# A change to a kernel

A Trainium2 kernel in Tile for eight cores. Each change is traced through the code before it is run; then its result is given, and at the end why.

## The inputs

From the reference program:

~~~python
D_MODEL = 1024
BATCH = 1
SEQ = 256
DEPTH = 2
GRID_W = 64
CTX_LEN = 256
D_FF = 2816
FFN_RES = 0.5
N_MOD = 9
EPS = 1e-6
CONV_CH = 512
CONV_GROUPS = 8
CONV_WIDTH = 31
NA_HEADS = 8
NA_HEAD_DIM = 64
NA_WIDTH = NA_HEADS * NA_HEAD_DIM
NA_WIN_R = 8
NA_WIN_C = 16
EVEN_IN = 2 * CONV_CH + 3 * NA_WIDTH
MIX_WIDTH = CONV_CH + NA_WIDTH
SC_WIDTH = D_MODEL
SC_CONV = 3
N_EVEN = (DEPTH + 1) // 2
N_ODD = DEPTH // 2
kernel_name = "hybrid_conformer_natten_shortconv_dit"
_first_inputs = setup_float32
_narrow_inputs = setup_float32
~~~

The reference program's inputs, by name, type and shape, before any split over the cores:

~~~text
x: bfloat16 [1, 256, 1024]
c: bfloat16 [1, 1024]
ctx: bfloat16 [1, 256, 1024]
c_ctx: bfloat16 [1024]
w_mod: bfloat16 [2, 1024, 9216]
b_mod: bfloat16 [2, 9216]
norm_g: bfloat16 [2, 6, 1024]
ff1_w_gu: bfloat16 [2, 1024, 5632]
ff1_w_down: bfloat16 [2, 2816, 1024]
ff2_w_gu: bfloat16 [2, 1024, 5632]
ff2_w_down: bfloat16 [2, 2816, 1024]
ev_w_in: bfloat16 [1, 1024, 2560]
ev_w_out: bfloat16 [1, 1024, 1024]
ev_dw_w: bfloat16 [1, 31, 512]
ev_dw_b: bfloat16 [1, 512]
ev_ln_g: bfloat16 [1, 512]
ev_ln_b: bfloat16 [1, 512]
ev_rpb: bfloat16 [1, 8, 15, 31]
od_w_in: bfloat16 [1, 1024, 3072]
od_conv_w: bfloat16 [1, 3, 1024]
od_w_out: bfloat16 [1, 1024, 1024]
~~~

## The kernel

This version passes the check below. Lines that stand in the diff are not repeated here, as marked.

~~~python
import numpy as np
import ml_dtypes
from concourse import mybir
import concourse.bass as bass
RG = [list(range(8))]
BF = mybir.dt.bfloat16
F32 = mybir.dt.float32
I32 = mybir.dt.int32
ALU = mybir.AluOpType
ACTF = mybir.ActivationFunctionType
AX = mybir.AxisListType
EPS = 1e-6
ALL8 = ("core_a", "core_b", "hbm")
MAGIC = 1597374464.0
C2, C1, C0 = 0.38859636, -1.278046, 1.88943646
RK1, RK2 = C1 / C2, C0 / C2
MS = (128, 128, 96)
def input_shard_spec():
    return {
        "ff1_w_down": (None, ALL8, None),
        "ff2_w_down": (None, ALL8, None),
        "ev_dw_w": (None, None, ALL8),
        "ev_dw_b": (None, ALL8),
        "ev_ln_g": (None, ALL8),
        "ev_ln_b": (None, ALL8),
        "ev_rpb": (None, ALL8, None, None),
        "od_conv_w": (None, None, ALL8),
        "od_w_out": (None, ALL8, None),
    }
def _consts():
    ident = np.eye(128, dtype=np.float32)
    anti = np.zeros((128, 128), np.float32)
    for q in range(128):
        anti[(q // 64) * 64 + 63 - (q % 64), q] = 1.0
    cen = np.tile(np.eye(64, dtype=np.float32) - 1.0 / 64.0, (2, 1))
    mask = np.zeros((128, 4, 64), np.float32)
    for p in range(128):
        w = 63 - (p % 64)
        cs = min(max(w - 8, 0), 64 - 16)
        for wk in range(64):
            if not (cs <= wk < cs + 16):
                mask[p, :, wk] = -1e30
    eps = np.zeros((128, 16), np.float32)
    tot = 1024.0 * EPS
    base = np.float32(np.float32(tot / 128).astype(ml_dtypes.bfloat16))
    eps[:, :] = base
# ... lines 47 to 53 stand in the diff
    from contextlib import ExitStack
    es = ExitStack()
    with es:
        pool = es.enter_context(tc.sbuf_pool(name="sb", bufs=1))
        rot = es.enter_context(tc.sbuf_pool(name="rot", bufs=2))
        pp = es.enter_context(tc.psum_pool(name="pp", bufs=1))
        dram = es.enter_context(tc.tile_pool(name="dr", bufs=1, space=bass.MemoryType.DRAM))
        pid = nc.sync.partition_id()
        def load(out, in_):
            return nc.sync.dma_start(out=out, in_=in_)
        def mm(out, lhsT, rhs, start, stop):
# ... lines 65 to 154 stand in the diff
        def rsqrt(src, n, parts=128, tag="rs"):
            y0 = rot.tile([128, n], I32, name=tag + "y0", tag=tag + "y0", bufs=1 if n > 16 else 2)
            nc.vector.tensor_scalar(y0[0:parts], src.bitcast(I32), -0.5, MAGIC, op0=ALU.mult, op1=ALU.add)
            yf = y0[0:parts].bitcast(F32)
            t = rot.tile([128, n], F32, name=tag + "t", tag=tag + "t", bufs=1 if n > 16 else 2)
            TT(t[0:parts], yf, yf, ALU.mult)
            TT(t[0:parts], t[0:parts], src, ALU.mult)
            nc.vector.scalar_tensor_tensor(t[0:parts], t[0:parts], RK1, t[0:parts], op0=ALU.add, op1=ALU.mult)
# ... lines 163 to 188 stand in the diff
        def svec(m1, g, nm):
            v = pool.tile([128, 8], F32, name=nm)
            nc.vector.scalar_tensor_tensor(v[:], m1, 1.0, g, op0=ALU.add, op1=ALU.mult)
            nc.vector.tensor_scalar(v[:], v[:], 32.0 * C2, None, op0=ALU.mult)
            return v
        def avec(m2, g, f, nm):
            v = pool.tile([128, 8], F32, name=nm)
# ... lines 196 to 201 stand in the diff
            junk = rot.tile([128, 1024], BF, name="junk", tag="big")
            for a in range(2):
                nc.scalar.activation(junk[:], t[:, a, :], ACTF.Square, accum_out=ss[:, a:a + 1])
            nc.vector.tensor_scalar(ss[:], ss[:], 1024.0 * EPS, None, op0=ALU.add)
            r = rsqrt(ss[:], 2, tag="rs0")
# ... lines 207 to 215 stand in the diff
                    nc.scalar.activation(h[:, k, :], ph[:], ACTF.Identity, bias=m0ev[:, 0, k, ci:ci + 1], scale=s0[:, k:k + 1])
# ... lines 217 to 223 stand in the diff
        for i, nm in enumerate(("x", "c")):
            for h in range(2):
                X[nm, h] = rot.tile([128, 8, 16], F32, name=f"X{nm}{h}", tag=f"X{nm}{h}")
                nc.vector.tensor_copy(X[nm, h][:], pso[:, :, i * 32 + h * 16:i * 32 + h * 16 + 16])
        def ffn(rhs, W, st):
            gu, dn = W
            hid = rot.tile([128, 3, 128], BF, name="hid", tag="hid", bufs=3)
            for i in range(3):
                M = MS[i]
                ps = pp.tile([128, 2, 128], F32, name="gups", tag="gu", bufs=3)
                for g in range(2):
                    for k in range(8):
                        mm(ps[0:M, g, :], gu[:, k, g * 352 + i * 128:g * 352 + i * 128 + M], rhs(k), k == 0, k == 7)
# ... lines 237 to 260 stand in the diff
            return r.unsqueeze(1).to_broadcast([128, 8, 16])
        def sumsq_rsqrt(sq):
            S = pp.tile([128, 16], F32, name="S", tag="S")
            mm(S[:], ones, epsr, True, False)
# ... lines 265 to 326 stand in the diff
        gsc = pool.tile([64, 1], F32, name="gsc")
        nc.vector.tensor_scalar(gsc[:], lnv[:, 1:2], C2, None, op0=ALU.mult)
        for t in range(2):
            nc.gpsimd.tensor_tensor(brev[t][:].rearrange("p r w -> p (r w)"), brev[t][:].rearrange("p r w -> p (r w)"), wmask, op=ALU.add)
        kk = pool.tile([64, 512], BF, name="kk")
        qq = pool.tile([64, 256], BF, name="qq")
        vv = pool.tile([128, 4, 64], BF, name="vv")
        xg = pool.tile([128, 288], BF, name="xg")
# ... lines 335 to 341 stand in the diff
                for g in range(2):
                    for k in range(8):
                        mm(ps[:, g, :], evw[:, k, 2 * g:2 * g + 2, :].rearrange("p a b -> p (a b)"), rhs(k), k == 0, k == 7)
                sgt = rot.tile([64, 128], F32, name="sgt", tag="sgt")
                nc.scalar.activation(sgt[:], ps[64:128, 0, :], ACTF.Tanh, scale=0.5)
                glu = rot.tile([64, 128], F32, name="glu", tag="glu")
                nc.vector.scalar_tensor_tensor(glu[:], sgt[:], 1.0, ps[0:64, 0, :], op0=ALU.add, op1=ALU.mult)
                nc.vector.tensor_scalar(xg[0:64, 15 + h * 128:143 + h * 128], glu[:], 0.5, None, op0=ALU.mult)
                lo = 0 if h else 1
                nc.vector.tensor_scalar(xg[64:128, h * 128 + lo - 1:h * 128 + 127], glu[:, lo:128], 0.5, None, op0=ALU.mult)
                nc.scalar.mul(qq[:, h * 128:(h + 1) * 128], ps[0:64, 1, :], 0.125)
                nc.vector.tensor_copy(kk[:, h * 128:(h + 1) * 128], ps[64:128, 1, :])
            else:
                for k in range(8):
# ... lines 356 to 362 stand in the diff
        ymix = pool.tile([128, 256], BF, name="ymix")
        for t in range(2):
            Sp = pp.tile([128, 512], F32, name="Sp", tag="gu", bufs=3)
            mm(Sp[:], qq[:, t * 128:(t + 1) * 128], kk[:], True, False)
            mm(Sp[:, 0:256], anti, brev[t][:].rearrange("p r w -> p (r w)"), False, True)
            nm_ = rot.tile([128, 1], F32, name="nmax", tag="nmax")
            nc.vector.tensor_reduce(nm_[:], Sp[:], axis=AX.X, op=ALU.max, negate=True)
            P = rot.tile([128, 512], BF, name="P", tag="P")
            den = rot.tile([128, 1], F32, name="den", tag="den")
            nc.scalar.activation(P[:], Sp[:], ACTF.Exp, bias=nm_[:], accum_out=den[:])
            rd = rot.tile([128, 1], F32, name="rd", tag="rd")
# ... lines 374 to 380 stand in the diff
            nc.vector.tensor_copy(pt[:], PT[:])
            yb = pp.tile([128, 128], F32, name="yb", tag="Y")
            for kt in range(4):
                mm(yb[64:128, :], vv[:, kt, :], pt[:, kt, :], kt == 0, kt == 3)
            nc.scalar.copy(ymix[64:128, t * 128:(t + 1) * 128], yb[64:128, :])
        cvp = pp.tile([64, 256], F32, name="cvp", tag="gu", bufs=3)
        for j in range(16):
            mm(cvp[:], cw[:, j, :], xg[:, j:j + 256], j == 0, j == 15)
        d2 = pool.tile([64, 256], BF, name="d2")
        nc.scalar.activation(d2[:], cvp[:], ACTF.Square, bias=cb[:])
        dd = pool.tile([64, 256], F32, name="dd")
        nc.vector.tensor_scalar(dd[:], cvp[:], cb[:], None, op0=ALU.add)
        vp = pp.tile([64, 256], F32, name="vp", tag="gu", bufs=3)
        mm(vp[:], o64[0:64, :], d2[:], True, True)
        vs = pool.tile([64, 256], F32, name="vs")
        nc.vector.tensor_scalar(vs[:], vp[:], EPS, None, op0=ALU.add)
# ... lines 397 to 471 stand in the diff
            nc.vector.tensor_copy(ot[:, 0:512], po[:, 0:512])
            nc.scalar.copy(ot[:, 512:1024], po[:, 512:1024])
            nc.sync.dma_start(out=outs[0][0, h * 128:(h + 1) * 128, :], in_=ot[:])
~~~

## The check

Each version is built for the chip and then run in the instruction-level simulator with its race detector on. The run must end, and the outputs must be finite and agree with the reference within bounds. A version can fail by a data race, a semaphore race, a deadlock, NaN or inf, wrong values, a read of memory that it has not written, or a refusal by the build. The simulator fills memory that was never written with NaN and refuses most reads of bytes that still belong to an earlier tile. Tile gives a tile its slot at its first write; tiles of one tag take their slots in the order in which the code first writes them, while other ready work may be reordered; a deadlock over slots is found when the kernel is built. The race detector takes semaphore waits and drains, with what follows from them, as order. Queue order serves between TensorE's matmuls and transposes, except in the row-tile case below; on another engine it does not order a compute instruction's write after an earlier compute instruction's read, whatever the distance. It also counts as data races, when nothing orders them, two engines on one PSUM bank and 32-partition quadrant, reads included; two matmuls from different row tiles of one tiling mode into one bank and quadrant; and two Pool instructions in which different Q7 cores both read or both write the same 16 partitions, the cores being counted from each operand's start partition. A wait on an engine's compute instruction covers its earlier compute instructions. Most reads of SBUF or PSUM bytes last written under another tensor's name are refused, padding included.

## Change 1, to the kernel above

~~~diff
--- before.py
+++ after.py
@@ -47,7 +47,7 @@
     eps[127, :] = tot - 127.0 * float(base)
     ones = np.ones((128, 128), np.float32)
     o64 = np.full((128, 64), 1.0 / 64.0, np.float32)
-    return np.concatenate([ident, anti, ones, mask.reshape(128, 256), cen, o64, eps], axis=1)
+    return np.concatenate([ident, ones, anti, mask.reshape(128, 256), cen, o64, eps], axis=1)
 def kernel(tc, ins, outs):
     nc = tc.nc
     x_in, ctx_in = ins["x"], ins["ctx"]
@@ -65,90 +65,121 @@
             nc.tensor.matmul(out, lhsT, rhs, start=start, stop=stop)
         def TT(out, a, b, op):
             nc.vector.tensor_tensor(out, a, b, op=op)
+        class Lazy:
+            def __init__(self, *a, **k):
+                self.a, self.t = (a, k), None
+            def __getitem__(self, i):
+                if self.t is None:
+                    self.t = rot.tile(*self.a[0], **self.a[1])
+                return self.t[i]
+        DEP = mybir.DependencyInfo(mybir.DependencyClass.Sync, mybir.DependencyReason.DATA)
+        todo = []
+        def pump_to(left):
+            pump(len(todo) - left)
+        def pump(n, ev=None):
+            for _ in range(n):
+                if todo:
+                    ld = todo.pop(0)()
+                    if ev is not None:
+                        tc.add_manual_dep(ld.ins, ev.ins.name, DEP, reason="pace")
         cvals = _consts().astype(ml_dtypes.bfloat16)
         cdram = nc.inline_tensor(cvals, name="ctab")
         ctab = pool.tile([128, cvals.shape[1]], BF, name="ctab")
+        ctb2 = pool.tile([128, 256], BF, name="ctb2")
         cc_row = pool.tile([16, 128], BF, name="cc_row")
-        load(cc_row[0:8, :], ins["c"][0, :].rearrange("(t f) -> t f", t=8))
-        load(cc_row[8:16, :], ins["c_ctx"][:].rearrange("(t f) -> t f", t=8))
-        load(ctab[:], cdram[:, :])
+        nc.scalar.dma_start(out=cc_row[0:8, :], in_=ins["c"][0, :].rearrange("(t f) -> t f", t=8))
+        nc.scalar.dma_start(out=cc_row[8:16, :], in_=ins["c_ctx"][:].rearrange("(t f) -> t f", t=8))
+        load(ctb2[:], cdram[:, 0:256])
         o = 0
         def cut(n):
             nonlocal o
             a = ctab[:, o:o + n]
             o += n
             return a
-        ident, anti, ones, wmask, cen, o64, epsr = [cut(n) for n in (128, 128, 128, 256, 64, 64, 16)]
-        def wm_load(l, lo, n, nm):
-            t = rot.tile([128, 8, n], BF, name=nm, tag="wm0" if n == 256 else "wm", bufs=1)
+        _id, _on, anti, wmask, cen, o64, epsr = [cut(n) for n in (128, 128, 128, 256, 64, 64, 16)]
+        ident, ones = ctb2[:, 0:128], ctb2[:, 128:256]
+        def wm_tile(l, lo, n, nm):
+            t = Lazy([128, 8, n], BF, name=nm, tag="sh0" if n == 256 else "wm", bufs=1)
             b = pool.tile([1, n], BF, name=nm + "b")
-            load(t[:], ins["w_mod"][l, :, bass.ds(pid * n + lo, n)].rearrange("(k p) n -> p k n", p=128))
-            load(b[:], ins["b_mod"][l:l + 1, bass.ds(pid * n + lo, n)])
-            return t, b
-        wm0 = wm_load(0, 0, 256, "wm0")
+            src = ins["w_mod"][l].rearrange("(k p) n -> p k n", p=128)
+            def ld(ks):
+                return lambda: load(t[:, ks, :], src[:, ks, bass.ds(pid * n + lo, n)])
+            return (t, b), [lambda: load(b[:], ins["b_mod"][l:l + 1, bass.ds(pid * n + lo, n)])], ld
+        wm0, ldb, ld = wm_tile(0, 0, 256, "wm0")
+        ld(slice(0, 8))()
+        ldb[0]()
         xt = {}
+        tokt = Lazy([128, 2, 2, 1024], BF, name="tok", tag="sh1", bufs=1)
         for nm, src in (("x", x_in), ("c", ctx_in)):
-            t = pool.tile([128, 2, 1024], BF, name="tok_" + nm)
-            load(t[:], src[0, :, :].rearrange("(a p) n -> p a n", p=128))
+            t = tokt[:, len(xt)]
+            for a in range(2):
+                load(t[:, a, :], src[0, a * 128:(a + 1) * 128, :])
             xt[nm] = t
         gn = pool.tile([96, 128], BF, name="gn")
         load(gn[:], ins["norm_g"].rearrange("l j (t f) -> (l j t) f", f=128))
         def ffn_w(l, which):
-            gu = pool.tile([128, 8, 704], BF, name=f"gu{l}{which}")
+            gu = pool.tile([128, 8, 704], BF, name=f"gu{l}{which}") if (l, which) != (1, 2) else Lazy([128, 8, 704], BF, name="gu12", tag="sh1", bufs=1)
             dn = pool.tile([128, 3, 1024], BF, name=f"dn{l}{which}")
             src = ins[f"ff{which}_w_gu"][l].rearrange("(k p) n -> p k n", p=128)
-            for kh in range(2):
-                ks = slice(kh * 4, kh * 4 + 4)
-                load(gu[:, ks, 0:352], src[:, ks, bass.ds(pid * 352, 352)])
-                load(gu[:, ks, 352:704], src[:, ks, bass.ds(pid * 352 + 2816, 352)])
+            for g in range(2):
+                for kh in range(2):
+                    ks = slice(kh * 4, kh * 4 + 4)
+                    todo.append(lambda ks=ks, g=g: load(gu[:, ks, g * 352:g * 352 + 352], src[:, ks, bass.ds(pid * 352 + g * 2816, 352)]))
             dsrc = ins[f"ff{which}_w_down"][l]
-            load(dn[:, 0:2, :], dsrc[0:256, :].rearrange("(a p) n -> p a n", p=128))
-            load(dn[0:96, 2, :], dsrc[256:352, :])
+            todo.append(lambda: load(dn[:, 0:2, :], dsrc[0:256, :].rearrange("(a p) n -> p a n", p=128)))
+            todo.append(lambda: load(dn[0:96, 2, :], dsrc[256:352, :]))
             return gu, dn
         W01 = ffn_w(0, 1)
-        wm1 = wm_load(0, 2048, 896, "wm1")
+        wm1, ldb, ld = wm_tile(0, 2048, 896, "wm1")
+        todo += ldb + [ld(slice(2 * i, 2 * i + 2)) for i in range(4)]
         own = pool.tile([64, 1024], BF, name="own")
         for i, src in enumerate((x_in, ctx_in)):
             for h in range(2):
-                load(own[i * 32 + h * 16:i * 32 + h * 16 + 16, :], src[0, bass.ds(pid * 16 + h * 128, 16), :])
+                todo.append(lambda i=i, h=h, src=src: load(own[i * 32 + h * 16:i * 32 + h * 16 + 16, :], src[0, bass.ds(pid * 16 + h * 128, 16), :]))
+        todo.append(lambda: load(ctab[:], cdram[:, :]))
         evw = pool.tile([128, 8, 5, 64], BF, name="evw")
         esrc = ins["ev_w_in"][0].rearrange("(k p) n -> p k n", p=128)
         for j in range(5):
-            load(evw[:, :, j, :], esrc[:, :, bass.ds(pid * 64 + 512 * j, 64)])
+            todo.append(lambda j=j: load(evw[:, :, j, :], esrc[:, :, bass.ds(pid * 64 + 512 * j, 64)]))
         evo = pool.tile([128, 1024], BF, name="evo")
-        load(evo[0:64, :], ins["ev_w_out"][0, bass.ds(pid * 64, 64), :])
-        load(evo[64:128, :], ins["ev_w_out"][0, bass.ds(pid * 64 + 512, 64), :])
+        for j in range(2):
+            todo.append(lambda j=j: load(evo[64 * j:64 * j + 64, :], ins["ev_w_out"][0, bass.ds(pid * 64 + 512 * j, 64), :]))
         dww = pool.tile([16, 128], BF, name="dww")
         nc.gpsimd.memset(dww[:], 0.0)
-        load(dww[0:16, 0:64], ins["ev_dw_w"][0, 0:16, :])
-        load(dww[0:15, 64:128], ins["ev_dw_w"][0, 16:31, :])
+        todo.append(lambda: load(dww[0:16, 0:64], ins["ev_dw_w"][0, 0:16, :]))
+        todo.append(lambda: load(dww[0:15, 64:128], ins["ev_dw_w"][0, 16:31, :]))
         lnr = pool.tile([3, 64], BF, name="lnr")
-        load(lnr[0:1, :], ins["ev_dw_b"][:, :])
-        load(lnr[1:2, :], ins["ev_ln_g"][:, :])
-        load(lnr[2:3, :], ins["ev_ln_b"][:, :])
+        for i, nm in enumerate(("ev_dw_b", "ev_ln_g", "ev_ln_b")):
+            todo.append(lambda i=i, nm=nm: load(lnr[i:i + 1, :], ins[nm][:, :]))
         tp = pool.tile([15, 128], BF, name="tp")
         nc.gpsimd.memset(tp[:], 0.0)
-        load(tp[:, 48:79], ins["ev_rpb"][0, 0, :, :])
+        todo.append(lambda: load(tp[:, 48:79], ins["ev_rpb"][0, 0, :, :]))
         tpd = dram.tile([15, 128], BF, name="tpd")
-        load(tpd[:, :], tp[:])
+        todo.append(lambda: load(tpd[:, :], tp[:]))
         brev = [pool.tile([128, 4, 64], BF, name=f"brev{t}") for t in range(2)]
         for r in range(4):
             s = tpd[:, :]
             ap = bass.AP(s.tensor, s.offset + (7 - r) * 128, [[1, 64], [128, 4], [1, 64]])
-            load(brev[r // 2][(r % 2) * 64:(r % 2) * 64 + 64, :, :], ap)
+            todo.append(lambda r=r, ap=ap: load(brev[r // 2][(r % 2) * 64:(r % 2) * 64 + 64, :, :], ap))
+        ocw = pool.tile([3, 128], BF, name="ocw")
+        todo.append(lambda: load(ocw[:], ins["od_conv_w"][0, :, :]))
+        n_early = len(todo)
         W02 = ffn_w(0, 2)
-        wm2 = wm_load(1, 0, 1152, "wm2")
+        wm2, ldb, ld = wm_tile(1, 0, 1152, "wm2")
+        todo += ldb + [ld(slice(i, i + 1)) for i in range(8)]
+        n_wm2 = len(todo)
         W11 = ffn_w(1, 1)
-        odw = pool.tile([128, 8, 3, 128], BF, name="odw")
+        n_w11 = len(todo)
+        odw = Lazy([128, 8, 3, 128], BF, name="odw", tag="sh2", bufs=1)
         osrc = ins["od_w_in"][0].rearrange("(k p) n -> p k n", p=128)
         for j in range(3):
-            load(odw[:, :, j, :], osrc[:, :, bass.ds(pid * 128 + 1024 * j, 128)])
+            todo.append(lambda j=j: load(odw[:, :, j, :], osrc[:, :, bass.ds(pid * 128 + 1024 * j, 128)]))
         odo = pool.tile([128, 1024], BF, name="odo")
-        load(odo[:], ins["od_w_out"][0, :, :])
-        ocw = pool.tile([3, 128], BF, name="ocw")
-        load(ocw[:], ins["od_conv_w"][0, :, :])
+        todo.append(lambda: load(odo[:], ins["od_w_out"][0, :, :]))
+        n_od = len(todo)
         W12 = ffn_w(1, 2)
-        ps = pp.tile([128, 16], BF, name="ps_c", tag="misc")
+        n_wm2, n_w11, n_od = (len(todo) - i for i in (n_wm2, n_w11, n_od))
+        ps = pp.tile([128, 16], BF, name="ps_c", tag="Y")
         nc.tensor.transpose(ps[:], cc_row[:], ident[0:16, 0:16])
         sc = pool.tile([128, 2, 8], BF, name="sc")
         nc.scalar.activation(sc[:].rearrange("p c k -> p (c k)"), ps[:], ACTF.Silu)
@@ -163,26 +194,27 @@
             out = rot.tile([128, n], F32, name=tag + "o", tag=tag + "o", bufs=1 if n > 16 else 2)
             nc.vector.scalar_tensor_tensor(out[0:parts], t[0:parts], RK2, yf, op0=ALU.add, op1=ALU.mult)
             return out
-        def gather(out, in_, pattern, stream, kind):
+        def gather(out, in_, pattern, stream, kind, ev=None, n=0):
             with tc.collective(replica_groups=RG, shared_outs=[out], sems=1, stream=stream) as cc:
                 (recv,) = cc.sems
                 inc = cc.remote_dma_broadcast_einops(out, in_, remote_sem=recv, **{kind: pattern})
                 cc.wait_inc(recv, inc, acquire=[out])
-        def modvec(wm, n, nm, stream):
+            pump(n, ev)
+        def modvec(wm, n, nm, stream, npump=0):
             t, b = wm
             nch = n // 128
-            ps = pp.tile([128, nch, 2], F32, name="ps_" + nm, tag="misc")
+            ps = pp.tile([128, nch, 2], F32, name="ps_" + nm, tag="Y")
             for j in range(nch):
                 for k in range(8):
                     mm(ps[:, j, :], t[:, k, j * 128:(j + 1) * 128], sc[:, :, k], k == 0, False)
                 mm(ps[:, j, :], b[0:1, j * 128:(j + 1) * 128], ones[0:1, 0:2], False, True)
             s = pool.tile([128, nch, 2], F32, name="s_" + nm)
-            nc.vector.tensor_copy(s[:], ps[:])
+            evi = nc.vector.tensor_copy(s[:], ps[:])
             ev = pool.tile([128, 8, nch, 2], F32, name="e_" + nm)
-            gather(ev[:], s[:], "R p n c -> S p R n c", stream, "repeat")
+            gather(ev[:], s[:], "R p n c -> S p R n c", stream, "repeat", evi, npump)
             return ev[:].rearrange("p r n c -> p (r n) c").rearrange("p (k t) c -> p k t c", t=8)
-        m0ev = modvec(wm0, 256, "m0", "mod")
-        psg = pp.tile([128, 96], BF, name="ps_g", tag="misc")
+        m0ev = modvec(wm0, 256, "m0", "mod", n_early)
+        psg = pp.tile([128, 96], BF, name="ps_g", tag="Y")
         nc.tensor.transpose(psg[:], gn[:], ident[0:96, 0:96])
         gT = pool.tile([128, 12, 8], F32, name="gT")
         nc.vector.tensor_copy(gT[:].rearrange("p j t -> p (j t)"), psg[:])
@@ -196,6 +228,7 @@
             nc.vector.scalar_tensor_tensor(v[:], m2, 32.0 * C2 * f, g, op0=ALU.mult, op1=ALU.mult)
             return v
         hfirst = {}
+        h0t = Lazy([128, 2, 8, 256], BF, name="h0", tag="sh2", bufs=1)
         for ci, nm in enumerate(("x", "c")):
             t = xt[nm]
             ss = pool.tile([128, 2], F32, name="ss_" + nm)
@@ -207,9 +240,9 @@
             for a in range(2):
                 nc.vector.tensor_scalar(t[:, a, :], t[:, a, :], r[:, a:a + 1], None, op0=ALU.mult)
             s0 = svec(m0ev[:, 1, :, ci], gT[:, 0, :], "s0_" + nm)
-            h = pool.tile([128, 8, 256], BF, name="h0_" + nm)
+            h = h0t[:, ci]
             for k in range(8):
-                ph = pp.tile([128, 256], BF, name="ph", tag="dn", bufs=2)
+                ph = pp.tile([128, 256], BF, name="ph", tag="dn", bufs=3)
                 for a in range(2):
                     nc.tensor.transpose(ph[:, a * 128:(a + 1) * 128], t[:, a, k * 128:(k + 1) * 128], ident)
                 if k % 2:
@@ -217,7 +250,7 @@
                 else:
                     nc.vector.tensor_scalar(h[:, k, :], ph[:], s0[:, k:k + 1], m0ev[:, 0, k, ci:ci + 1], op0=ALU.mult, op1=ALU.add)
             hfirst[nm] = h
-        pso = pp.tile([128, 8, 64], BF, name="ps_own", tag="misc")
+        pso = pp.tile([128, 8, 64], BF, name="ps_own", tag="Y")
         for k in range(8):
             nc.tensor.transpose(pso[:, k, :], own[:, k * 128:(k + 1) * 128], ident[0:64, 0:64])
         X = {}
@@ -237,24 +270,26 @@
                 sg = rot.tile([128, 128], F32, name="sg", tag="sg", bufs=3)
                 nc.scalar.activation(sg[0:M], ps[0:M, 0, :], ACTF.Silu)
                 TT(hid[0:M, i, :], sg[0:M], ps[0:M, 1, :], ALU.mult)
-            return down(lambda i: hid[0:MS[i], i, :], lambda i, j: dn[0:MS[i], i, j * 128:(j + 1) * 128], 3, st)
-        def down(rhs, lhs, nk, st):
+            return down(lambda i: hid[0:MS[i], i, :], lambda i, j: dn[0:MS[i], i, j * 128:(j + 1) * 128], 3, st, 1)
+        def down(rhs, lhs, nk, st, n=0):
             snd = rot.tile([128, 8, 8, 16], BF, name="snd" + st, tag="snd" + st, bufs=2 if st in "AB" else 1)
-            for q in range(2):
-                ps = pp.tile([128, 4, 128], F32, name="dnps", tag="dn", bufs=2)
-                for j in range(4):
-                    for i in range(nk):
-                        mm(ps[:, j, :], lhs(i, q * 4 + j), rhs(i), i == 0, i == nk - 1)
-                o = snd[:, :, q * 4:(q + 1) * 4, :].rearrange("p d j t -> p j d t")
-                i_ = ps[:].rearrange("p j (d t) -> p j d t", t=16)
-                if q == 0:
-                    nc.scalar.copy(o, i_)
+            js = ((0, 1, 2), (3, 4, 5), (6, 7))
+            ps = [pp.tile([128, len(g), 128], F32, name="dnps", tag="dn", bufs=3) for g in js]
+            for part in ([list(range(nk - 1))] if nk > 1 else []) + [[nk - 1]]:
+                for g, p in zip(js, ps):
+                    for jj, j in enumerate(g):
+                        for i in part:
+                            mm(p[:, jj, :], lhs(i, j), rhs(i), i == 0 and (jj == 0 or nk == 1), i == nk - 1 and (jj == len(g) - 1 or nk == 1))
+            for gi, (g, p) in enumerate(zip(js, ps)):
+                o = snd[:, :, g[0]:g[-1] + 1, :].rearrange("p d j t -> p j d t")
+                i_ = p[:].rearrange("p j (d t) -> p j d t", t=16)
+                if gi % 2 == 0:
+                    evi = nc.scalar.copy(o, i_)
                 else:
-                    nc.vector.tensor_copy(o, i_)
+                    evi = nc.vector.tensor_copy(o, i_)
             rcv = rot.tile([128, 8, 128], BF, name="rcv" + st, tag="rcv" + st, bufs=2 if st in "AB" else 1)
-            gather(rcv[:], snd[:].rearrange("p d j t -> p d (j t)"), "R p S f -> S p R f", st, "rearrange")
+            gather(rcv[:], snd[:].rearrange("p d j t -> p d (j t)"), "R p S f -> S p R f", st, "rearrange", evi, n)
             return rcv
-        hvt = {}
         def bc_t(v):
             return v.unsqueeze(2).to_broadcast([128, 8, 16])
         def bc_k(r):
@@ -265,62 +300,125 @@
             for k in range(8):
                 mm(S[:], ones, sq[:, k, :], False, k == 7)
             return rsqrt(S[:], 16)
-        def post(rcv, key, a):
+        def newX(key):
+            return rot.tile([128, 8, 16], F32, name=f"X{key[0]}{key[1]}", tag=f"X{key[0]}{key[1]}")
+        def sumY(rcv):
             Y = pp.tile([128, 8, 16], F32, name="Y", tag="Y")
             for s in range(8):
                 mm(Y[:].rearrange("p k t -> p (k t)"), ident, rcv[:, s, :], s == 0, s == 7)
-            sq = rot.tile([128, 8, 16], BF, name="sq", tag="sq")
-            nc.scalar.activation(sq[:], Y[:], ACTF.Square)
-            Z = rot.tile([128, 8, 16], F32, name="Z", tag="Z")
+            return Y
+        def t16(nm, dt=F32):
+            return rot.tile([128, 8, 16], dt, name=nm, tag=nm)
+        def square(src):
+            sq = t16("sq", BF)
+            nc.scalar.activation(sq[:], src, ACTF.Square)
+            return sq
+        def post(rcv, key, a):
+            Y = sumY(rcv)
+            sq = square(Y[:])
+            Z = t16("Z")
             TT(Z[:], Y[:], bc_t(a[:]), ALU.mult)
             r = sumsq_rsqrt(sq)
             TT(Z[:], Z[:], bc_k(r[:]), ALU.mult)
-            Xn = rot.tile([128, 8, 16], F32, name=f"X{key[0]}{key[1]}", tag=f"X{key[0]}{key[1]}")
+            Xn = newX(key)
             TT(Xn[:], Z[:], X[key][:], ALU.add)
             X[key] = Xn
-        def pre(key, s, m0, st):
-            sq = rot.tile([128, 8, 16], BF, name="sq", tag="sq")
-            nc.scalar.activation(sq[:], X[key][:], ACTF.Square)
-            G = rot.tile([128, 8, 16], F32, name="G", tag="G")
+        def hv_tile(st):
+            return rot.tile([128, 8, 8, 16], BF, name="hv" + st, tag="hv" + st, bufs=2 if st in "AB" else 1)
+        def post_pre(rcv, key, a, s, m0, st, n=0):
+            post(rcv, key, a)
+            sq = square(X[key][:])
+            G = t16("G")
             TT(G[:], X[key][:], bc_t(s[:]), ALU.mult)
             r = sumsq_rsqrt(sq)
             TT(G[:], G[:], bc_k(r[:]), ALU.mult)
             hs = rot.tile([128, 8, 16], BF, name="hs" + st, tag="hs" + st)
-            TT(hs[:], G[:], bc_t(m0), ALU.add)
-            hv = rot.tile([128, 8, 8, 16], BF, name="hv" + st, tag="hv" + st, bufs=2 if st in "AB" else 1)
-            gather(hv[:].rearrange("p r k t -> p r (k t)"), hs[:].rearrange("p k t -> p (k t)"), "R p f -> S p R f", st, "repeat")
-            hvt[key] = hv
-            return lambda k: hv[:, :, k, :]
+            evi = nc.vector.tensor_tensor(hs[:], G[:], bc_t(m0), op=ALU.add)
+            hv = hv_tile(st)
+            gather(hv[:].rearrange("p r k t -> p r (k t)"), hs[:].rearrange("p k t -> p (k t)"), "R p f -> S p R f", st, "repeat", evi, n)
+            return hv
+        def post_send(rcv, key, a, s, sa, st, n=0):
+            Xs = t16("Xs")
+            TT(Xs[:], X[key][:], bc_t(s[:]), ALU.mult)
+            Y = sumY(rcv)
+            sq = square(Y[:])
+            Zs = t16("Zs")
+            TT(Zs[:], Y[:], bc_t(sa[:]), ALU.mult)
+            Z = t16("Z")
+            TT(Z[:], Y[:], bc_t(a[:]), ALU.mult)
+            r = sumsq_rsqrt(sq)
+            TT(Zs[:], Zs[:], bc_k(r[:]), ALU.mult)
+            hs = rot.tile([128, 8, 16], BF, name="hs" + st, tag="hs" + st)
+            evi = nc.vector.tensor_tensor(hs[:], Zs[:], Xs[:], op=ALU.add)
+            hv = hv_tile(st)
+            gather(hv[:].rearrange("p r k t -> p r (k t)"), hs[:].rearrange("p k t -> p (k t)"), "R p f -> S p R f", st, "repeat", evi, n)
+            TT(Z[:], Z[:], bc_k(r[:]), ALU.mult)
+            Xn = newX(key)
+            TT(Xn[:], Z[:], X[key][:], ALU.add)
+            X[key] = Xn
+            r2 = sumsq_rsqrt(square(Xn[:]))
+            rx = rot.tile([128, 8, 16], F32, name="rx" + st, tag="rx" + st)
+            gather(rx[:], r2[:], "R p f -> S p R f", "r" + st, "repeat")
+            return hv, rx[:].rearrange("p r t -> p (r t)")
+        def bias_cols(m0, lhs, ms, nm):
+            n = len(ms)
+            mb = pool.tile([128, 8], BF, name="mb_" + nm)
+            nc.vector.tensor_copy(mb[:], m0)
+            ps = pp.tile([128, n], F32, name="psb_" + nm, tag="S")
+            for i, M in enumerate(ms):
+                for k in range(8):
+                    mm(ps[0:M, i:i + 1], lhs(k, i), mb[:, k:k + 1], k == 0, k == 7)
+            out = pool.tile([128, n], F32, name="bc_" + nm)
+            for i, M in enumerate(ms):
+                nc.vector.tensor_copy(out[0:M, i:i + 1], ps[0:M, i:i + 1])
+            return out
+        def ffn_s(hv, rx, bias, W, st, n=0):
+            gu, dn = W
+            hid = rot.tile([128, 3, 128], BF, name="hid", tag="hid", bufs=3)
+            for i in range(3):
+                M = MS[i]
+                ps = pp.tile([128, 2, 128], F32, name="gups", tag="gu", bufs=3)
+                for g in range(2):
+                    for k in range(8):
+                        mm(ps[0:M, g, :], gu[:, k, g * 352 + i * 128:g * 352 + i * 128 + M], hv[:, :, k, :], k == 0, k == 7)
+                tg = rot.tile([128, 2, 128], F32, name="tg", tag="tg", bufs=2)
+                for g in range(2):
+                    TT(tg[0:M, g, :], ps[0:M, g, :], rx[0:M, :], ALU.mult)
+                sg = rot.tile([128, 128], F32, name="sg", tag="sg", bufs=3)
+                nc.scalar.activation(sg[0:M], tg[0:M, 0, :], ACTF.Silu, bias=bias[0:M, i:i + 1])
+                nc.vector.scalar_tensor_tensor(hid[0:M, i, :], tg[0:M, 1, :], bias[0:M, 3 + i:4 + i], sg[0:M], op0=ALU.add, op1=ALU.mult)
+            return down(lambda i: hid[0:MS[i], i, :], lambda i, j: dn[0:MS[i], i, j * 128:(j + 1) * 128], 3, st, n)
+        def ffn_bias(m0, W, nm):
+            return bias_cols(m0, lambda k, i: W[0][:, k, (i // 3) * 352 + (i % 3) * 128:(i // 3) * 352 + (i % 3) * 128 + MS[i % 3]], MS + MS, nm)
         ST = {("x", 0): "A", ("x", 1): "B", ("c", 0): "C", ("c", 1): "D"}
         LAT = [("x", 0), ("x", 1)]
         keys = LAT + [("c", 0), ("c", 1)]
+        hm = {}
         rcv = {}
+        m1ev = None
         for key in keys:
             h = hfirst[key[0]]
+            ci = 0 if key[0] == "x" else 1
             rcv[key] = ffn(lambda k, h=h, key=key: h[:, k, key[1] * 128:(key[1] + 1) * 128], W01, ST[key])
-            if key == ("x", 1):
+            if m1ev is None:
                 m1ev = modvec(wm1, 896, "m1", "mod")
-        a0 = {nm: avec(m1ev[:, 0, :, ci], gT[:, 1, :], 0.5, "a0" + nm) for ci, nm in enumerate("xc")}
-        s1 = {nm: svec(m1ev[:, 2, :, ci], gT[:, 2, :], "s1" + nm) for ci, nm in enumerate("xc")}
-        hm = {}
-        for key in keys:
-            ci = 0 if key[0] == "x" else 1
-            post(rcv[key], key, a0[key[0]])
-            hm[key] = pre(key, s1[key[0]], m1ev[:, 1, :, ci], ST[key])
-        psw = pp.tile([128, 16], BF, name="ps_w", tag="misc")
+                a0 = {nm: avec(m1ev[:, 0, :, ci], gT[:, 1, :], 0.5, "a0" + nm) for ci, nm in enumerate("xc")}
+                s1 = {nm: svec(m1ev[:, 2, :, ci], gT[:, 2, :], "s1" + nm) for ci, nm in enumerate("xc")}
+            hm[key] = post_pre(rcv[key], key, a0[key[0]], s1[key[0]], m1ev[:, 1, :, ci], ST[key], 1)
+        psw = pp.tile([128, 16], BF, name="ps_w", tag="Y")
         nc.tensor.transpose(psw[:], dww[:], ident[0:16, 0:16])
         wT = pool.tile([128, 16], F32, name="wT")
         nc.vector.tensor_copy(wT[:], psw[:])
         cw = pool.tile([128, 16, 64], BF, name="cw")
         for j in range(16):
             nc.gpsimd.tensor_scalar(cw[:, j, :], cen, wT[:, j:j + 1], None, op0=ALU.mult)
-        psl = pp.tile([64, 3], BF, name="ps_l", tag="misc")
+        psl = pp.tile([64, 3], BF, name="ps_l", tag="Y")
         nc.tensor.transpose(psl[:], lnr[:], ident[0:3, 0:3])
         lnb16 = pool.tile([64, 3], BF, name="lnb16")
         nc.vector.tensor_copy(lnb16[:], psl[:])
         lnv = pool.tile([64, 3], F32, name="lnv")
         nc.vector.tensor_copy(lnv[:], psl[:])
-        psb = pp.tile([64, 1], F32, name="ps_b", tag="misc")
+        psb = pp.tile([64, 1], F32, name="ps_b", tag="Y")
         mm(psb[:], cen[0:64, :], lnb16[:, 0:1], True, True)
         cb = pool.tile([64, 1], F32, name="cb")
         nc.vector.tensor_copy(cb[:], psb[:])
@@ -335,7 +433,8 @@
         nc.gpsimd.memset(xg[:], 0.0)
         for key in keys:
             h = key[1]
-            rhs = hm[key]
+            hv = hm[key]
+            rhs = lambda k, hv=hv: hv[:, :, k, :]
             lat = key[0] == "x"
             ps = pp.tile([128, 3, 128], F32, name="evps", tag="gu", bufs=3)
             if lat:
@@ -356,7 +455,7 @@
                     mm(ps[0:64, 1, :], evw[:, k, 3, :], rhs(k), k == 0, k == 7)
                 nc.vector.tensor_copy(kk[:, 256 + h * 128:256 + (h + 1) * 128], ps[0:64, 1, :])
             hc = rot.tile([128, 8, 8, 16], BF, name="hc", tag="big")
-            nc.vector.tensor_copy(hc[:].rearrange("p k r t -> p r k t"), hvt[key][:])
+            nc.vector.tensor_copy(hc[:].rearrange("p k r t -> p r k t"), hv[:])
             for k in range(8):
                 mm(ps[:, 2, 0:64], hc[:, k, :, :].rearrange("p r t -> p (r t)"), evw[:, k, 4, :], k == 0, k == 7)
             nc.scalar.copy(vv[:, (0 if lat else 2) + h, :], ps[:, 2, 0:64])
@@ -374,7 +473,7 @@
             nc.vector.reciprocal(rd[:], den[:])
             dg = rot.tile([128, 128], BF, name="dg", tag="dg")
             nc.vector.tensor_scalar(dg[:], ident, rd[:], None, op0=ALU.mult)
-            PT = pp.tile([128, 4, 128], F32, name="PT", tag="dn", bufs=2)
+            PT = pp.tile([128, 4, 128], F32, name="PT", tag="dn", bufs=3)
             for kt in range(4):
                 mm(PT[:, kt, :], P[:, kt * 128:(kt + 1) * 128], dg[:], True, True)
             pt = rot.tile([128, 4, 128], BF, name="pt", tag="pt")
@@ -397,75 +496,88 @@
         rv = rsqrt(vs[:], 256, parts=64, tag="rsc")
         TT(dd[:], dd[:], rv[0:64], ALU.mult)
         nc.scalar.activation(ymix[0:64, :], dd[:], ACTF.Silu, bias=lnv[:, 2:3], scale=gsc[:])
+        def mulvec(x, y, nm):
+            v = pool.tile([128, 8], F32, name=nm)
+            TT(v[:], x[:], y[:], ALU.mult)
+            return v
         a1 = avec(m1ev[:, 3, :, 0], gT[:, 3, :], 1.0, "a1")
         s2 = svec(m1ev[:, 5, :, 0], gT[:, 4, :], "s2")
+        sa1 = mulvec(a1, s2, "sa1")
         a2 = avec(m1ev[:, 6, :, 0], gT[:, 5, :], 0.5, "a2")
         for key in LAT:
             h = key[1]
-            rcv[key] = down(lambda i, h=h: ymix[:, h * 128:(h + 1) * 128], lambda i, j: evo[:, j * 128:(j + 1) * 128], 1, ST[key])
-        for key in LAT:
-            post(rcv[key], key, a1)
-            hm[key] = pre(key, s2, m1ev[:, 4, :, 0], ST[key])
-        m2ev = modvec(wm2, 1152, "m2", "mod")
-        L1 = {}
-        for k3 in range(3):
-            L1["s", k3] = svec(m2ev[:, 3 * k3 + 1, :, 0], gT[:, 6 + 2 * k3, :], f"ls{k3}")
-            L1["a", k3] = avec(m2ev[:, 3 * k3 + 2, :, 0], gT[:, 7 + 2 * k3, :], 1.0 if k3 == 1 else 0.5, f"la{k3}")
-        psc = pp.tile([128, 3], BF, name="ps_oc", tag="misc")
+            rcv[key] = down(lambda i, h=h: ymix[:, h * 128:(h + 1) * 128], lambda i, j: evo[:, j * 128:(j + 1) * 128], 1, ST[key], 2)
+            hm[key] = post_send(rcv[key], key, a1, s2, sa1, ST[key], 1)
+        b02 = ffn_bias(m1ev[:, 4, :, 0], W02, "f02")
+        psc = pp.tile([128, 3], BF, name="ps_oc", tag="Y")
         nc.tensor.transpose(psc[:], ocw[:], ident[0:3, 0:3])
         ocT = pool.tile([128, 3], F32, name="ocT")
         nc.vector.tensor_copy(ocT[:], psc[:])
         ocd = pool.tile([128, 3, 128], BF, name="ocd")
         for j in range(3):
             nc.gpsimd.tensor_scalar(ocd[:, j, :], ident, ocT[:, j:j + 1], None, op0=ALU.mult)
+        m2ev = None
+        L1 = {}
         for key in LAT:
-            rcv[key] = ffn(hm[key], W02, ST[key])
+            rcv[key] = ffn_s(*hm[key], b02, W02, ST[key], 1)
+            if m2ev is None:
+                pump_to(n_wm2)
+                m2ev = modvec(wm2, 1152, "m2", "mod")
+                for k3 in range(3):
+                    L1["s", k3] = svec(m2ev[:, 3 * k3 + 1, :, 0], gT[:, 6 + 2 * k3, :], f"ls{k3}")
+                    L1["a", k3] = avec(m2ev[:, 3 * k3 + 2, :, 0], gT[:, 7 + 2 * k3, :], 1.0 if k3 == 1 else 0.5, f"la{k3}")
+                sa2 = mulvec(a2, L1["s", 0], "sa2")
+                sa3 = mulvec(L1["a", 0], L1["s", 1], "sa3")
+                sa4 = mulvec(L1["a", 1], L1["s", 2], "sa4")
+            hm[key] = post_send(rcv[key], key, a2, L1["s", 0], sa2, ST[key], 2)
+        pump_to(n_w11)
+        b11 = ffn_bias(m2ev[:, 0, :, 0], W11, "f11")
         for key in LAT:
-            post(rcv[key], key, a2)
-            hm[key] = pre(key, L1["s", 0], m2ev[:, 0, :, 0], ST[key])
-        for key in LAT:
-            rcv[key] = ffn(hm[key], W11, ST[key])
-        for key in LAT:
-            post(rcv[key], key, L1["a", 0])
-            hm[key] = pre(key, L1["s", 1], m2ev[:, 3, :, 0], ST[key])
+            rcv[key] = ffn_s(*hm[key], b11, W11, ST[key], 2)
+            hm[key] = post_send(rcv[key], key, L1["a", 0], L1["s", 1], sa3, ST[key], 2)
+        pump_to(n_od)
+        bo = bias_cols(m2ev[:, 3, :, 0], lambda k, i: odw[:, k, i, :], (128, 128, 128), "od")
         cx = pool.tile([128, 258], BF, name="cx")
         nc.gpsimd.memset(cx[:], 0.0)
         bg = pool.tile([128, 256], F32, name="bg")
         for key in LAT:
             h = key[1]
-            rhs = hm[key]
-            ps = pp.tile([128, 3, 128], F32, name="odps", tag="gu", bufs=3)
-            for g in (1, 2, 0):
+            hv, rx = hm[key]
+            ps = pp.tile([128, 2, 128], F32, name="odps", tag="gu", bufs=3)
+            ps2 = pp.tile([128, 128], F32, name="odps2", tag="gu", bufs=3)
+            for g, o in ((1, ps[:, 0, :]), (2, ps[:, 1, :]), (0, ps2[:])):
                 for k in range(8):
-                    mm(ps[:, g, :], odw[:, k, g, :], rhs(k), k == 0, k == 7)
+                    mm(o, odw[:, k, g, :], hv[:, :, k, :], k == 0, k == 7)
+            tg = rot.tile([128, 2, 128], F32, name="tg", tag="tg", bufs=2)
+            for g in range(2):
+                TT(tg[:, g, :], ps[:, g, :], rx, ALU.mult)
             cs = rot.tile([128, 128], F32, name="cs", tag="cs")
-            nc.scalar.copy(cs[:], ps[:, 1, :])
-            TT(cx[:, 1 + h * 128:129 + h * 128], cs[:], ps[:, 2, :], ALU.mult)
-            nc.scalar.copy(bg[:, h * 128:(h + 1) * 128], ps[:, 0, :])
+            nc.scalar.activation(cs[:], tg[:, 0, :], ACTF.Identity, bias=bo[:, 1:2])
+            nc.vector.scalar_tensor_tensor(cx[:, 1 + h * 128:129 + h * 128], tg[:, 1, :], bo[:, 2:3], cs[:], op0=ALU.add, op1=ALU.mult)
+            TT(bg[:, h * 128:(h + 1) * 128], ps2[:], rx, ALU.mult)
         ym2 = pool.tile([128, 256], BF, name="ym2")
         for h in range(2):
             cp = pp.tile([128, 128], F32, name="cp", tag="gu", bufs=3)
             for j in range(3):
                 mm(cp[:], ocd[:, j, :], cx[:, h * 128 + j:h * 128 + j + 128], j == 0, j == 2)
-            TT(ym2[:, h * 128:(h + 1) * 128], bg[:, h * 128:(h + 1) * 128], cp[:], ALU.mult)
+            nc.vector.scalar_tensor_tensor(ym2[:, h * 128:(h + 1) * 128], bg[:, h * 128:(h + 1) * 128], bo[:, 0:1], cp[:], op0=ALU.add, op1=ALU.mult)
             key = ("x", h)
-            rcv[key] = down(lambda i, h=h: ym2[:, h * 128:(h + 1) * 128], lambda i, j: odo[:, j * 128:(j + 1) * 128], 1, ST[key])
+            rcv[key] = down(lambda i, h=h: ym2[:, h * 128:(h + 1) * 128], lambda i, j: odo[:, j * 128:(j + 1) * 128], 1, ST[key], 2)
+            hm[key] = post_send(rcv[key], key, L1["a", 1], L1["s", 2], sa4, ST[key], 2)
+        pump(100)
+        b12 = ffn_bias(m2ev[:, 6, :, 0], W12, "f12")
         for key in LAT:
-            post(rcv[key], key, L1["a", 1])
-            hm[key] = pre(key, L1["s", 2], m2ev[:, 6, :, 0], ST[key])
-        for key in LAT:
-            rcv[key] = ffn(hm[key], W12, ST[key])
-        for key in LAT:
+            rcv[key] = ffn_s(*hm[key], b12, W12, ST[key])
             h = key[1]
             st = ST[key]
             post(rcv[key], key, L1["a", 2])
             fs = rot.tile([128, 8, 16], BF, name="hs" + st, tag="hs" + st)
             nc.vector.tensor_copy(fs[:], X[key][:])
-            fv = rot.tile([128, 8, 8, 16], BF, name="hv" + st, tag="hv" + st, bufs=2 if st in "AB" else 1)
+            fv = hv_tile(st)
             gather(fv[:].rearrange("p r k t -> p r (k t)"), fs[:].rearrange("p k t -> p (k t)"), "R p f -> S p R f", st, "repeat")
             fc = rot.tile([128, 8, 8, 16], BF, name="fc", tag="big")
             nc.vector.tensor_copy(fc[:].rearrange("p k r t -> p r k t"), fv[:])
-            po = pp.tile([128, 1024], BF, name="po", tag="dn", bufs=2)
+            po = pp.tile([128, 1024], BF, name="po", tag="dn", bufs=3)
             for k in range(8):
                 nc.tensor.transpose(po[:, k * 128:(k + 1) * 128], fc[:, k, :, :].rearrange("p r t -> p (r t)"), ident)
             ot = rot.tile([128, 1024], BF, name="ot", tag="big")
~~~

### Trace

1. Hunks in order.
 - `_consts` swaps anti and ones.
 - Setup adds `Lazy`, `todo`, `pump` and `ctb2`. It moves cc_row to the ACT queue, defers most loads, and adds the tags sh0, sh1 and sh2.
 - `gather` and `modvec` gain pumps, and PSUM tag misc becomes Y.
 - h0 becomes lazy, and tag dn goes to 3 slots.
 - `down` uses three banks with fewer start flags.
 - `post` and `pre` become `post_pre` and `post_send`. `bias_cols` and `ffn_s` are new, and streams rA and rB carry `rx`.
 - The layer loops, the odd mixer and the tail follow the new forms.

2. Constants. `[ident, ones, anti, ...]` puts ident at columns 0-127 and ones at 128-255. `ctb2` loads `cdram[:, 0:256]`, and ident and ones are cut from it in that order. The cut of ctab reads `_id, _on, anti, wmask, cen, o64, epsr` with 128,128,128,256,64,64,16, matching the new order. The first use of ctab is `epsr` in `sumsq_rsqrt`, so its load must be issued before that.

3. The todo list, counted.
 - W01 6, wm1 1+4 (11), own 4 (15), ctab (16), evw 5 (21), evo 2 (23), dww 2 (25).
 - lnr 3 (28), tp (29), tpd (30), brev 4 (34), ocw (35). So `n_early` = 35.
 - W02 to 41, wm2 1+8 to 50, W11 to 56, odw and odo to 60, W12 to 66.
 - The remainders are n_wm2 = 16, n_w11 = 10, n_od = 6.

 `m0ev` pumps 35, leaving 31. ctab, own, W01 and wm1 are then all issued before `pso`, the first `ffn` and `modvec(wm1...)`.

4. Does any reader come in the code before its load?
 - The first loop pumps 1 in `ffn` and 1 in `post_pre` for four keys: 31 to 23. That covers W02 (6), the bias of wm2 and its first slice.
 - The even mixer pumps 2+1 twice: 17. W02 is complete before `b02`.
 - `ffn_s` for x0 pumps 1: 16. `pump_to(n_wm2)` pumps 0, and wm2 is complete at `modvec(wm2...)`.
 - Then 2, 1, 2 leave 11. `pump_to(n_w11)` brings 10, so W11 is complete before `b11`.
 - The W11 loop pumps 8, leaving 2. `pump_to(n_od)` gets -4, an empty range, and odw and odo are already in.
 - The first odd `down` takes the last two, and `pump(100)` finds none. `b12` has gu12.

 No reader precedes its load.

5. Closures: does a lambda see a rebound name? `ks`, `g`, `i`, `h`, `src`, `j`, `nm`, `r` and `ap` are bound as defaults. `dsrc`, `dn`, `b` and `t` belong to their own call. `ld(slice(...))` is called at once, while `ld` is still right. `esrc` and `osrc` are never rebound. The kernel-level `o` is reused in the odd loop, after `cut` has finished.

6. Shared slots: can a successor be written in the code before its predecessor's last reader?
 - wm: wm2's first load is item 42, the seventh pump of the first loop. `modvec(wm1...)` ran in trip 1, after the first pump.
 - sh1: tok's last readers are the `ph` transposes. gu12 starts at item 61, in the W11 loop.
 - sh2: h0's last reader is the fourth `ffn`. odw starts at item 57.
 - sh0 has only wm0.

 Each waits only on work already placed, so no cycle forms. Sizes: sh1 is max(8192, 11264) and sh2 max(8192, 6144), so sharing shrinks SBUF by about 14 KiB, against a few KiB of new small tiles.

7. PSUM slots. gu 3 + dn 3 + S 1 + Y 1 = 8 banks, and no misc remains. With Y at one slot, does any Y tile need another before its own release? psl is copied twice before psb is written; pso is read at once; `sumY` is read by Square, `Zs` and `Z` with no other Y between; modvec copies out directly. None nests. S in `bias_cols` is emptied before the next `sumsq_rsqrt`.

8. `down` with nk = 3. Groups (0,1,2), (3,4,5), (6,7) occupy 1536, 1536 and 1024 bytes, one bank each. Start is set only for `i == 0 and jj == 0`. Does jj = 1 at i = 0 add to stale data? The Trainium skill's PSUM page says a first_mm write clears bits over the whole bank and written quadrants, and a later write without it overwrites where clear. All outputs span 128 partitions, so the start at jj = 0 clears jj = 1 and 2, whose first writes overwrite. Part [2] then adds, with no further start in the bank. If jj = 1 ran ahead of jj = 0 it would break, but both write one bank of one tile, where Tile gives two TensorE instructions queue order, and jj = 0 is written first in the code. Stop falls on the last jj only; the passing `Sp` pair already stops over columns 0-255 alone while all 512 are read.

9. `down` with nk = 1. The part list is [[0]], and start and stop are true for every jj. A later start clears only the bits of a finished product. The copies alternate ACT, DVE, ACT over separate banks.

10. Arithmetic of `post_send`. hs = Y·(a·s)·r + X·s = s·Xn. The receiver needs s·Xn·r2 + m0, and W^T(s·Xn)·r2 + W^T m0 is formed from `rx` and `bias_cols`. `svec` carries 32·C2 and `avec` 32·C2·f, so the products sa1 to sa4 carry both factors for r and r2. The pairings agree: a1 with s2, a2 with ls0, la0 with ls1, la1 with ls2. Bias columns m1ev 4 and m2ev 0, 3, 6 are those the removed `pre` calls used.

11. `rx` layout. r2 is [128,16], equal on all partitions through `ones`. The broadcast gives [p, R, t], flattened to r t. The moving operand `hv[:, :, k, :]` also runs r, t. `rx[0:M, :]` is [M,128], so the columns line up.

12. `bias_cols` writes `ps[0:M, i:i + 1]`. For M = 96 only rows 0-95 are written, and only those are copied and read. i = 0..2 is the gate and 3..5 the up half; `ffn_s` uses `i` and `3 + i`. odw order 0, 1, 2 matches bo: 1 to cs, 2 to cx, 0 added to bg before cp. The cx padding stays zero.

13. Operand rules. TT of ps with rx, bg's TT, and `ym2` each have one PSUM input. The scalar_tensor_tensor calls with two SBUF inputs start at partition 0. Pointer scalars are fp32 `[P,1]`. cc_row on the ACT queue is a plain copy.

14. `ap` is now built from `tpd[:, :]` before tpd is written. Only the issue matters for order: item 30 writes tpd, and items 31-34 read it. The manual edges name `ld.ins` and the earlier `evi`, so a load waiting on earlier work makes no cycle. The inner working of `add_manual_dep` and of streams rA and rB is the builder's and not printed.

15. Rotating slots. `rso` has two: r is last read by the Z multiply and r2 by its send, and the third needs only one of the two slots, whose reads are already placed. X tags have two, for old and new. odps takes two gu slots per key; the second key's `ps2` waits on the first key's reads.

16. Weighing. No fault was followed to the end. The riskiest new access is the non-start write to jj = 1 and 2 of a dn bank, closed by `i == 0 and (jj == 0 or nk == 1)` coming first in the same bank. Residual doubt rests on the manual edges and the extra streams. The forecast is a pass.

Verdict before the run: it passes the check (chance of passing: 77 in 100).

### Result

The version passed the check.

## Why change 1 passed

A near version produced NaN or inf:

~~~text
concourse.bass_interp.WorkerFailure: Worker process crashed during simulation: 1 (exit code 1), 2 (exit code 1), 3 (exit code 1), 4 (exit code 1), 5 (exit code 1), 7 (exit code 1), 8 (exit code 1)
Worker 1 raised bass_rust.NonfiniteError: ps_oc_1567 has 384 nan elements, 100%
(The other workers' errors are in this exception's `raised`, and on stderr.)
~~~

From that version to this one (the hunks that bear on the fault; 4 others are left out):

~~~diff
--- before.py
+++ after.py
@@ -160,9 +162,13 @@
             ap = bass.AP(s.tensor, s.offset + (7 - r) * 128, [[1, 64], [128, 4], [1, 64]])
             todo.append(lambda r=r, ap=ap: load(brev[r // 2][(r % 2) * 64:(r % 2) * 64 + 64, :, :], ap))
+        ocw = pool.tile([3, 128], BF, name="ocw")
+        todo.append(lambda: load(ocw[:], ins["od_conv_w"][0, :, :]))
         n_early = len(todo)
         W02 = ffn_w(0, 2)
         wm2, ldb, ld = wm_tile(1, 0, 1152, "wm2")
         todo += ldb + [ld(slice(i, i + 1)) for i in range(8)]
+        n_wm2 = len(todo)
         W11 = ffn_w(1, 1)
+        n_w11 = len(todo)
         odw = Lazy([128, 8, 3, 128], BF, name="odw", tag="sh2", bufs=1)
         osrc = ins["od_w_in"][0].rearrange("(k p) n -> p k n", p=128)
@@ -171,7 +177,7 @@
         odo = pool.tile([128, 1024], BF, name="odo")
         todo.append(lambda: load(odo[:], ins["od_w_out"][0, :, :]))
-        ocw = pool.tile([3, 128], BF, name="ocw")
-        todo.append(lambda: load(ocw[:], ins["od_conv_w"][0, :, :]))
+        n_od = len(todo)
         W12 = ffn_w(1, 2)
+        n_wm2, n_w11, n_od = (len(todo) - i for i in (n_wm2, n_w11, n_od))
         ps = pp.tile([128, 16], BF, name="ps_c", tag="Y")
         nc.tensor.transpose(ps[:], cc_row[:], ident[0:16, 0:16])
~~~

The likeliest break is a deferred load. A lambda in `todo` runs only when a `pump` reaches it, and Tile orders a read only after writes already placed in the code, so a reader placed before its load gets unwritten memory. The code decides this, and the settled fact that the simulator fills such memory with NaN gives the symptom.

Here `ocw` is appended just before `n_early = len(todo)`, as item 35, and `modvec(wm0, 256, "m0", "mod", n_early)` issues all 35 items. `nc.tensor.transpose(psc[:], ocw[:], ident[0:3, 0:3])` comes much later.

In the near version `ocw` was appended after `odo`. There `n_early` is 34, W02 brings 40, wm2 49, W11 55, odw 58, odo 59, ocw 60. Even with this version's pumps, the four first-loop keys (8) and the two mixer keys (6) bring only 48 items before `psc`. So `ocw` was unwritten, and its transpose gave "ps_oc_1567 has 384 nan elements, 100%": 128 × 3 is the whole tile.

The other readers keep their order too. W02 ends at item 41 of 49 issued before `b02`, wm2 at 50 of 50 before `modvec(wm2...)`, and W11 at 56 of 56 before `b11`.

The trace in hindsight. Steps 3 and 4 decided it: they count `ocw` as item 35 and let `m0ev` issue 35, though step 4 never names the `psc` reader. Step 6 is false in "wm2's first load is item 42, the seventh pump": item 42 is the bias row, which goes to its own pool tile. The shared slot is first written by item 43, the eighth pump, still after `modvec(wm1...)`. Step 16 ranked the dn banks riskiest; the near run points to load order instead. Step 14 rested on builder behaviour that is not printed. The pass settles the doubts on manual edges and on streams rA and rB for the build and simulator only; a chip run is not run.

To carry over. When loads become a queue issued by counted pumps, number every item and compare that number with the items issued before each reader in the code, small side tensors included.
